# A change to a kernel

A Trainium2 kernel in Tile for eight cores. Each change is traced through the code before it is run; then its result is given, and at the end why.

## The inputs

From the reference program:

~~~python
D_MODEL = 2048
BATCH = 1
SEQ = 512
DEPTH = 1
HEAD_DIM = 128
N_MIX_HEADS = D_MODEL // HEAD_DIM
FOX_HEADS = N_MIX_HEADS // 2
NSA_HEADS = N_MIX_HEADS - FOX_HEADS
NSA_KV_HEADS = 2
NSA_GROUP = NSA_HEADS // NSA_KV_HEADS
N_BRANCH = 3
D_FF = 4 * D_MODEL
ROPE_THETA = 10000.0
Q_BLOCK = 128
CMP_LEN = 32
CMP_STRIDE = 16
CMP_HIDDEN = 2 * HEAD_DIM
SEL_BLOCK = 64
SEL_TOPK = 16
WINDOW = 512
NORM_EPS = 1e-6
ATTN_SCALE = HEAD_DIM ** -0.5
FOX_W = FOX_HEADS * HEAD_DIM
NSA_W = NSA_HEADS * HEAD_DIM
KV_W = NSA_KV_HEADS * HEAD_DIM
IN_SIZES = (FOX_W, FOX_W, FOX_W, FOX_HEADS, NSA_W, KV_W, KV_W, KV_W, KV_W, KV_W, KV_W, N_BRANCH * NSA_HEADS)
D_IN = 3 * FOX_W + FOX_HEADS + NSA_W + 6 * KV_W + N_BRANCH * NSA_HEADS
kernel_name = 'hybrid_fox_nsa_block'
_drawn_inputs = setup_float32
def setup_float32(seed: int = 0) -> dict:
    key = jax.random.key(0)
    ks = jax.random.split(key, 24)
    L = DEPTH
    f32 = jnp.float32
    def nrm(k, shape, scale):
        return jax.random.normal(k, shape, f32) * scale
    return {
        'x': nrm(ks[0], (BATCH, SEQ, D_MODEL), 1.0),
        'c': nrm(ks[1], (BATCH, D_MODEL), 1.0),
        'w_ada': nrm(ks[2], (L, D_MODEL, 6 * D_MODEL), D_MODEL ** -0.5),
        'b_ada': nrm(ks[3], (L, 6 * D_MODEL), 0.02),
        'norm1_g': 1.0 + nrm(ks[4], (L, D_MODEL), 0.05),
        'w_in': nrm(ks[5], (L, D_MODEL, D_IN), D_MODEL ** -0.5),
        'b_forget': jax.random.uniform(ks[6], (L, FOX_HEADS), f32, 1.0, 4.0),
        'fox_q_norm': 1.0 + nrm(ks[7], (L, HEAD_DIM), 0.05),
        'fox_k_norm': 1.0 + nrm(ks[8], (L, HEAD_DIM), 0.05),
        'nsa_q_norm': 1.0 + nrm(ks[9], (L, HEAD_DIM), 0.05),
        'cmp_k_norm': 1.0 + nrm(ks[10], (L, HEAD_DIM), 0.05),
        'slc_k_norm': 1.0 + nrm(ks[11], (L, HEAD_DIM), 0.05),
        'win_k_norm': 1.0 + nrm(ks[12], (L, HEAD_DIM), 0.05),
        'cmp_pe_k': nrm(ks[13], (L, CMP_LEN, HEAD_DIM), 0.2),
        'cmp_w1_k': nrm(ks[14], (L, CMP_LEN * HEAD_DIM, CMP_HIDDEN), (CMP_LEN * HEAD_DIM) ** -0.5),
        'cmp_w2_k': nrm(ks[15], (L, CMP_HIDDEN, HEAD_DIM), CMP_HIDDEN ** -0.5),
        'cmp_pe_v': nrm(ks[16], (L, CMP_LEN, HEAD_DIM), 0.2),
        'cmp_w1_v': nrm(ks[17], (L, CMP_LEN * HEAD_DIM, CMP_HIDDEN), (CMP_LEN * HEAD_DIM) ** -0.5),
        'cmp_w2_v': nrm(ks[18], (L, CMP_HIDDEN, HEAD_DIM), CMP_HIDDEN ** -0.5),
        'w_out': nrm(ks[19], (L, D_MODEL, D_MODEL), D_MODEL ** -0.5),
        'norm2_g': 1.0 + nrm(ks[20], (L, D_MODEL), 0.05),
        'w_up': nrm(ks[21], (L, D_MODEL, D_FF), D_MODEL ** -0.5),
        'w_down': nrm(ks[22], (L, D_FF, D_MODEL), D_FF ** -0.5),
    }
def setup_float32(seed=0):
    import zlib
    import numpy as np
    out = dict(_drawn_inputs(seed))
    spreads = {}
    factors = {'norm1_g': 4.072,
     'fox_q_norm': 8.0,
     'fox_k_norm': 8.0,
     'nsa_q_norm': 8.0,
     'cmp_k_norm': 8.0,
     'slc_k_norm': 8.0,
     'win_k_norm': 8.0,
     'cmp_pe_k': 8.0,
     'cmp_pe_v': 4.72,
     'norm2_g': 2.743}
    for name, (base, spread) in spreads.items():
        noise = np.random.default_rng([zlib.crc32(name.encode()), seed]).standard_normal(out[name].shape)
        drawn = base * np.exp(spread * noise) if base else spread * noise
        out[name] = jnp.asarray(drawn.astype(out[name].dtype))
    for name, factor in factors.items():
        out[name] = (out[name] * factor).astype(out[name].dtype)
    return out
def setup_inputs():
    return {k: jnp.asarray(v).astype(jnp.bfloat16) for k, v in setup_float32(0).items()}
~~~

## The kernel

This version passes the check below. Parts that the changes do not touch are left out, as marked.

~~~python
import contextlib
import numpy as np
import concourse.tile as tile
from concourse import mybir
import concourse.bass as bass
BF = mybir.dt.bfloat16
F32 = mybir.dt.float32
HF = mybir.dt.float16
A = mybir.AluOpType
AF = mybir.ActivationFunctionType
X = mybir.AxisListType.X
C8 = ("core_a", "core_b", "hbm")
C4 = ("core_b", "hbm")
G8 = [list(range(8))]
EPS = 1e-6
NEG = -1e30
def input_shard_spec():
    return {
        "w_out": (None, None, C8),
        "w_up": (None, None, C8),
        "w_down": (None, None, C8),
        "cmp_w1_k": (None, C4, None),
        "cmp_w1_v": (None, C4, None),
        "cmp_pe_k": (None, C4, None),
        "cmp_pe_v": (None, C4, None),
    }
# ... lines 27 to 49 left out
URGENCY = [
# ... lines 51 to 65 left out
class Plan:
    LAG = {"PE": 0.16, "ACT": 0.16, "DVE": 0.14, "POOL": 0.2, "NET": 0.0, "LOAD": 0.0, "SP": 0.0}
    def __init__(self, rings, urgency=None):
        self.rings, self.ops, self.urgency = rings, [], urgency
    def add(self, eng, cost, fn, *needs, take=(), ends=(), at=0.0):
        engs = eng if isinstance(eng, tuple) else (eng,)
        costs = cost if isinstance(cost, tuple) else (cost,)
        take = [take] if isinstance(take, str) else list(take or ())
        ends = [(len(self.ops), take[0]) if e == "self" else e if isinstance(e, tuple) else (e, self.ops[e]["take"][0]) for e in ends]
        self.ops.append(dict(eng=engs, cost=costs, fn=fn, many=isinstance(eng, tuple), needs=[n for n in needs if n is not None],
                             take=take, ends=ends, at=at))
        return len(self.ops) - 1
    def longest(self):
        rank = [0.0] * len(self.ops)
        for i in reversed(range(len(self.ops))):
            o = self.ops[i]
            rank[i] += min(o["cost"]) + self.LAG[o["eng"][0]]
            for d in o["needs"]:
                rank[d] = max(rank[d], rank[i])
        return rank
# ... lines 86 to 121 left out
def kernel(tc, ins, outs):
    nc = tc.nc
    MM = nc.tensor.matmul
    TR = nc.tensor.transpose
    ACT = nc.scalar.activation
    CP = nc.scalar.copy
    V = nc.vector
    E = mybir.EngineType
# ... lines 130 to 133 left out
    SYNC = mybir.DependencyInfo(mybir.DependencyClass.Sync, mybir.DependencyReason.DATA)
    SOON = mybir.DependencyInfo(mybir.DependencyClass.NoSync, mybir.DependencyReason.DATA)
    def behind(op, after):
        tc.add_manual_dep(op.ins, after.ins.name, SOON, reason="an exchange is not over before this")
        return op
    def gate(dma, after):
        tc.add_manual_dep(dma.ins, after.ins.name, SYNC, reason="keeps the load behind the exchange")
        return dma
    with tc.sbuf_pool(name="sb", bufs=1) as P, \
            tc.sbuf_pool(name="rot", bufs=3) as RT, \
            tc.tile_pool(name="ps", bufs=1, space=bass.MemoryType.PSUM) as PS, \
            contextlib.ExitStack() as stack:
        ALL = {E.PE, E.Activation, E.DVE, E.SP, E.Pool}
        stack.enter_context(tc.manual_schedule(engines=ALL))
        def sb(shape, dt, name, tag=None):
            return P.tile(shape, dt, name=name, tag=tag or name)
        def score(shape=(128, 512), dt=F32):
            return PS.tile(list(shape), dt, name="big", tag="big", bufs=2)
        def held(shape=(128, 512), dt=F32):
            return PS.tile(list(shape), dt, name="held", tag="held", bufs=2)
        turn = [0]
        def big(shape=(128, 512), dt=F32):
            turn[0] += 1
            return (score if turn[0] % 2 else held)(shape, dt)
        def trp(shape=(128, 512), dt=BF):
            return PS.tile(list(shape), dt, name="trp", tag="trp", bufs=2)
        def smp(shape=(128, 512), dt=F32):
            return PS.tile(list(shape), dt, name="smp", tag="smp", bufs=2)
        tick = sb([128, 8], F32, "tick")
        ticks = [0]
        def gather(dst, src, then=None):
            with tc.collective(replica_groups=G8, shared_outs=[dst], sems=1) as cc:
                n = cc.remote_dma_broadcast_einops(dst, src, remote_sem=cc.sems[0], repeat="R p f -> S p R f")
                if then is not None:
                    ticks[0] += 1
                    then(nc.gpsimd.memset(tick[:, ticks[0]:ticks[0] + 1], 0.0))
                cc.wait_inc(cc.sems[0], n, acquire=[dst])
# ... lines 171 to 175 left out
        def ada_tile(name):
            return P.tile([128, 8448], BF, name=name, tag="ada", bufs=2)
        def ada_view(t):
            return t[:, 0:8192].rearrange("p (k f) -> p k f", k=16)
        def load_ada(t, blocks, kk, after=None):
            for i, b in enumerate(blocks):
                d = dma(out=t[:, kk * 8:kk * 8 + 8, i * 256:(i + 1) * 256],
                        in_=w_ada[:, kk * 8:kk * 8 + 8, bass.ds(pid * 256 + b * 2048, 256)])
                if after is not None:
                    gate(d, after)
# ... lines 186 to 216 left out
        def load_wtm(q, i):
            k2, (lo, n, col) = slice(4 * q, 4 * q + 4), wtm_cols[i]
            return dma(out=wtm[:, k2, lo:lo + n], in_=w_in[:, k2, bass.ds(col, n)])
# ... lines 220 to 246 left out
        def mod_cols(w, halves=(0, 1), ps=None, ms=range(4)):
            if ps is None:
                ps = smp([128, 2, 4])
            for kh in halves:
                for m in ms:
                    for k in range(8 * kh, 8 * kh + 8):
                        MM(ps[:, kh, m:m + 1], lhsT=w[:, k, m * 128:(m + 1) * 128], rhs=cT[:, k:k + 1], start=(k % 8 == 0), stop=(k % 8 == 7))
            return ps
        def add_bias(out, ps, m, b):
            V.tensor_tensor(out, ps[:, 0, m:m + 2], bT[:, b, :], A.add)
            return V.tensor_tensor(out, ps[:, 1, m:m + 2], out, A.add)
# ... lines 258 to 261 left out
        def xsum(a, mid=2048):
            ACT(junk[:, 0:mid], xt[:, a, 0:mid], AF.Square, accum_out=ss1[:, a:a + 1])
            if mid < 2048:
                V.tensor_tensor_reduce(junk[:, mid:2048], xt[:, a, mid:2048], xt[:, a, mid:2048], 1.0 / 2048, EPS, A.mult, A.add, ssb[:, a:a + 1])
            ACT(rstd1[:, a:a + 1], ss1[:, a:a + 1], AF.Ln, scale=1.0 / 2048, bias=epst[:] if mid == 2048 else ssb[:, a:a + 1])
            ACT(rstd1[:, a:a + 1], rstd1[:, a:a + 1], AF.Exp, scale=-0.5)
        def xscale(a):
            V.tensor_scalar(xt[:, a, :].bitcast(HF), xt[:, a, :], rstd1[:, a:a + 1], None, A.mult)
        def xtrans(a, bank, on_act=(), groups=range(4), later=False):
            left = []
            for kg in groups:
                pt = bank(dt=HF)
                for kk in range(4):
                    k = 4 * kg + kk
                    TR(pt[:, kk * 128:(kk + 1) * 128], xt[:, a, k * 128:(k + 1) * 128].bitcast(HF), idh[:])
                def drain(kg=kg, pt=pt):
                    (CP if kg in on_act else V.tensor_copy)(
                        hT[:, 4 * kg:4 * kg + 4, a * 128:(a + 1) * 128], pt[:].rearrange("p (k t) -> p k t", k=4))
                left.append(drain) if later else drain()
            return left
        idle = smp()
        def warm(n, to=None):
            for _ in range(n):
                to = idle[:] if to is None else to
                MM(to, lhsT=ident, rhs=tb[:, 0:to.shape[-1]], start=True, stop=True)
        xsum(0)
        cc_ = sb([128, 16], F32, "cc_")
        scT = sb([128, 16], F32, "scT")
        cT = sb([128, 16], HF, "cT")
        pt = trp([128, 128])
        TR(pt[:, 0:16], vca[:], ident[0:16, 0:16])
        V.tensor_copy(cc_[:], pt[:, 0:16])
        ACT(scT[:], cc_[:], AF.Exp, scale=-1.0)
        V.tensor_scalar(scT[:], scT[:], 1.0, None, A.add)
        V.reciprocal(scT[:], scT[:])
        V.tensor_tensor(cT[:], scT[:], cc_[:], A.mult)
        xscale(0)
        xsum(1)
        xscale(1)
        xtrans(0, big)
        warm(2)
        ps = mod_cols(ada1, (0,))
        warm(2)
        xtrans(1, big, (1, 3))
        bT = sb([128, 6, 2], F32, "bT")
        g1T = sb([128, 16], F32, "g1T")
        pt = trp([128, 128])
        TR(pt[:, 0:28], vcb[:], ident[0:28, 0:28])
        V.tensor_copy(bT[:], pt[:, 0:12].rearrange("p (h b) -> p b h", h=2))
        V.tensor_copy(g1T[:], pt[:, 12:28])
        warm(2)
        mod_cols(ada1, (1,), ps)
        warm(7)
        xsum(2, 1536)
        add_bias(pay[:, 0:2], ps, 0, 0)
# ... lines 317 to 320 left out
        xsum(3)
        x2 = xtrans(2, trp, (), (0, 1), True) + xtrans(2, smp, (2, 3), (2, 3), True)
        gate(load_wtm(0, 2), pay_op)
        for q in range(1, 4):
# ... lines 325 to 330 left out
        dma(out=tf[:], in_=tf_d[:, :])
        rope = sb([128, 1024], HF, "rope")
        cosT, sinT = rope[:, 0:512], rope[:, 512:1024]
        dma(out=rope[:], in_=rope_d[:, :])
        w2 = sb([128, 2, 2, 128], BF, "w2")
# ... lines 336 to 345 left out
        a1 = sb([128, 8, 2], F32, "a1")
        V.scalar_tensor_tensor(a1[:], evm[:, :, 2:4], 1.0, g1T[:].rearrange("p (r h) -> p r h", h=2), A.add, A.mult)
        wz = evm[:, :, 4:36].bitcast(BF).rearrange("p r (h c) -> p r h c", h=2)
        def zcols(q):
            to = wtm[:, 4 * q:4 * q + 4, :].rearrange("p (r h) f -> p r h f", h=2)
            V.tensor_copy(to[:, :, :, 320:321], wz[:, 2 * q:2 * q + 2, :, bass.ds(pid, 1)])
            V.tensor_copy(to[:, :, :, 321:324], wz[:, 2 * q:2 * q + 2, :, bass.ds(pid * 3 + 8, 3)])
        def affine(k, lo, hi, on_act=False):
            sc, sh, z = a1[:, k // 2, k % 2:k % 2 + 1], evm[:, k // 2, k % 2:k % 2 + 1], hT[:, k, lo:hi]
            if on_act:
                ACT(z, z, AF.Identity, scale=sc, bias=sh)
            else:
                V.tensor_scalar(z, z, sc, sh, A.mult, A.add)
        ptm = [big([128, 324]) for _ in range(4)]
        def proj(k, a):
            MM(ptm[a][:], lhsT=hT[:, k, a * 128:(a + 1) * 128], rhs=wtm[:, k, :], start=(k == 0), stop=(k == 15))
# ... lines 362 to 372 left out
        for k in range(4, 8):
# ... lines 374 to 377 left out
            if k == 5:
                x3 = xtrans(3, trp, (), (0, 1), True)
        for drain in x3:
            drain()
# ... lines 382 to 392 left out
        for k in range(12, 16):
            affine(k, 0, 512)
        kvs = sb([128, 4, 192], HF, "kvs", tag="kvs")
        fv = sb([128, 4, 128], BF, "fv")
        zz = sb([128, 4, 4], F32, "zz")
        kv_out = []
        for a in range(4):
# ... lines 400 to 403 left out
            if a > 0:
                b = a - 1
                (V.tensor_copy if b % 2 else CP)(fv[:, b, :], ptm[b][:, 192:320])
        kva = sb([128, 8, 768], HF, "kva", tag="K")
        gather(kva[:], kvs[:].rearrange("p a f -> p (a f)"))
        V.tensor_copy(fv[:, 3, :], ptm[3][:, 192:320])
# ... lines 410 to 416 left out
        qg = sb([128, 2], F32, "qg")
        sq_d = float(128 ** -0.5)
        class Head:
            def __init__(self, name, ps, gain):
                self.ps, self.gain = ps, gain
                self.o = sb([128, 512], HF, name)
            def square(self):
                self.sq = RT.tile([128, 512], BF, name="sq", bufs=3)
                ACT(self.sq[:], self.ps[:], AF.Square)
            def total(self):
                self.pn = smp()
                MM(self.pn[:], lhsT=ones[:], rhs=self.sq[:], start=True, stop=True)
            def root(self):
                self.rs = RT.tile([128, 512], F32, name="rs", bufs=2)
                ACT(self.rs[:], self.pn[:], AF.Ln, scale=1.0 / 128, bias=epst[:])
                ACT(self.rs[:], self.rs[:], AF.Exp, scale=-0.5)
            def scaled(self):
                V.scalar_tensor_tensor(self.o[:], self.ps[:], self.gain, self.rs[:], A.mult, A.mult)
            def rotate(self):
                self.pr = smp()
                MM(self.pr[:], lhsT=rot, rhs=self.o[:], start=True, stop=True)
            def roped(self, out):
                t1 = RT.tile([128, 512], HF, name="t1", bufs=2)
                t2 = RT.tile([128, 512], HF, name="t2", bufs=2)
                V.tensor_tensor(t2[:], self.o[:], cosT, A.mult)
                V.tensor_tensor(t1[:], self.pr[:], sinT, A.mult)
                V.tensor_tensor(out, t1[:], t2[:], A.add)
        def fm(ps, blk, lo, hi):
            for k in range(lo, hi):
                MM(ps[:], lhsT=wfm[:, k, blk * 128:(blk + 1) * 128], rhs=hT[:, k, :], start=(k == 0), stop=(k == 15))
        pt = trp([128, 128])
        TR(pt[:, 0:24], vcc[:], ident[0:24, 0:24])
        V.tensor_copy(vcT[:], pt[:, 0:24])
        V.tensor_scalar(qg[:, 0:1], vcT[:, 0:1], sq_d, None, A.mult)
        V.tensor_scalar(qg[:, 1:2], vcT[:, 2:3], sq_d, None, A.mult)
        fkg, ckg, skg, wkg, g2T = vcT[:, 1:2], vcT[:, 3:4], vcT[:, 4:5], vcT[:, 5:6], vcT[:, 6:8]
        plan = Plan({"big": 2, "held": 2, "trp": 2, "smp": 2, "sq": 3, "rs": 2, "pr": 4, "pT": 4}, URGENCY)
        op = plan.add
        mm = lambda n: 0.263 * n / 512 + 0.004
        vread = lambda w: 0.065 + w / 960
        act = lambda w: 0.052 + w / 1200
        half16 = lambda w: 0.069 + w / 3840
        zf = sb([128, 4], F32, "zf")
        lf = sb([128, 4], F32, "lf")
        ab = sb([128, 4], F32, "ab")
        gts = sb([128, 4, 3], F32, "gts")
        ncm = sb([128, 4], F32, "ncm")
        negc = sb([65, 512], BF, "negc")
        t = {}
        z1 = op("DVE", .01, lambda: None)
        g1 = op("ACT", .1, lambda: ACT(gts[:], zz[:, :, 1:4], AF.Exp, scale=-1.0), z1)
        g2 = op("DVE", .08, lambda: V.tensor_scalar(gts[:], gts[:], 1.0, None, A.add), g1)
        gates = op("DVE", .15, lambda: V.reciprocal(gts[:], gts[:]), g2)
        f1 = op("DVE", .13, lambda: V.tensor_scalar(zf[:], zz[:, :, 0], bfg[:], None, A.add), z1)
        f2 = op("DVE", .07, lambda: V.tensor_scalar(ab[:], zf[:], -1.0, None, A.mult), f1)
        f3 = op("DVE", .07, lambda: V.tensor_tensor(ab[:], ab[:], zf[:], A.max), f2)
        f4 = op("ACT", .1, lambda: ACT(ab[:], ab[:], AF.Exp, scale=-1.0), f3)
        f5 = op("ACT", .19, lambda: ACT(ab[:], ab[:], AF.Ln, bias=onesf[:, 0:1]), f4)
        f6 = op("DVE", .07, lambda: V.tensor_scalar(zf[:], zf[:], 0.0, None, A.min), f3)
        f7 = op("DVE", .07, lambda: V.tensor_tensor(lf[:], zf[:], ab[:], A.subtract), f5, f6)
        lp = sb([128, 4], F32, "lp")
        def l_sum():
            V.memset(lp[:, 0:1], 0.0)
            V.tensor_copy(lp[:, 1:2], lf[:, 0:1])
            V.tensor_tensor(lp[:, 2:3], lf[:, 0:1], lf[:, 1:2], A.add)
            V.tensor_tensor(lp[:, 3:4], lp[:, 2:3], lf[:, 2:3], A.add)
        def c_mm():
            t["c"] = pc = smp([128, 4])
            MM(pc[:], lhsT=tri, rhs=lf[:], start=True, stop=False)
            MM(pc[:], lhsT=onesf[:], rhs=lp[:], start=False, stop=True)
        l0 = op("DVE", .4, l_sum, f7)
        c0 = op("PE", .5, c_mm, l0, take="smp")
        cl = op("DVE", .07, lambda: V.tensor_scalar(ncm[:], t["c"][:], -1.0, None, A.mult), c0, ends=[c0])
        for i in range(3):
            cl = op("DVE", .07, lambda i=i: V.tensor_copy(c3[:, :, 32 * i], ncm[:]), cl)
            if i < 2:
                cl = op("DVE", .07, lambda i=i: V.tensor_tensor(ncm[:], ncm[:], c3[:, :, 32 * i], A.subtract), cl)
        def r_mm():
            t["r"] = smp([65, 512])
            for a in range(4):
                MM(t["r"][:, a * 128:(a + 1) * 128], lhsT=c3[:, a, :], rhs=ident, start=True, stop=True)
        r0 = op("PE", .28, r_mm, cl, take="smp")
        neg = op("ACT", .48, lambda: CP(negc[:], t["r"][:]), r0, ends=[r0])
        nqr = sb([128, 512], HF, "nqr")
        krs = sb([128, 512], HF, "krs")
        krw = sb([128, 512], HF, "krw")
        def fm_ops(hd, name, blk, gain, after=None, arrive=0.0):
            first = None
            for k in range(0, 16, 2):
                def go(k=k):
                    if k == 0:
                        hd[name] = Head(name, held(), gain)
                    fm(hd[name].ps, blk, k, k + 2)
                after = op("PE", 2 * mm(512), go, after, take="held" if k == 0 else None, at=arrive)
                first = after if first is None else first
            return first, after
        def norm_ops(hd, name, first, last):
            a = op("ACT", .478, lambda: hd[name].square(), last, take="sq")
            b = op("PE", mm(512), lambda: hd[name].total(), a, take="smp", ends=[a])
            c = op("ACT", 1.25, lambda: hd[name].root(), b, ends=[b], take="rs")
            return op("DVE", .663, lambda: hd[name].scaled(), c, ends=[first, c])
        def rope_ops(hd, name, out, done):
            a = op("PE", mm(512), lambda: hd[name].rotate(), done, take="smp")
            b = op("DVE", 1.4, lambda: hd[name].roped(out), a, ends=[a])
            return b
        H = {}
        nq_first, nq_last = fm_ops(H, "nqT", 0, qg[:, 1:2])
        nq_done = norm_ops(H, "nqT", nq_first, nq_last)
        nq_rope = rope_ops(H, "nqT", nqr[:], nq_done)
        fq_first, fq_last = fm_ops(H, "fqT", 1, qg[:, 0:1], nq_last)
        fq_done = norm_ops(H, "fqT", fq_first, fq_last)
        fk_first, fk_last = fm_ops(H, "fkT", 2, fkg, fq_last, 12.5)
        fk_done = norm_ops(H, "fkT", fk_first, fk_last)
        ksr = sb([128, 4, 128], HF, "ksr")
        kwr = sb([128, 4, 128], HF, "kwr")
        kcv = sb([128, 2, 4, 128], HF, "kcv")
        vslc = sb([128, 4, 128], HF, "vslc")
        vwin = sb([128, 4, 128], HF, "vwin")
        slot = lambda j: kva[:, bass.ds(grp * 4 + j, 1), :].rearrange("p o (a f) -> p (o a) f", f=192)
        xb = sb([128, 2, 8, 31], HF, "xb")
        def t4(pt, src):
            for a in range(4):
                TR(pt[:, a * 128:(a + 1) * 128], src[:, a, :], idh[:])
        def shifted(i):
            V.tensor_tensor(xb[:, i], kcT[:, i, bass.ds(jq * 8, 496)].rearrange("p (n b) -> p b n", b=16)[:, 0:8, :],
                            vcT[:, 8 + 8 * i:16 + 8 * i].unsqueeze(2).broadcast_to([128, 8, 31]), A.add)
        def pool_values():
            nc.gpsimd.tensor_copy(vslc[:], slot(3)[:, :, 0:128])
            nc.gpsimd.tensor_copy(vwin[:, :, 0:64], slot(2)[:, :, 128:192])
            nc.gpsimd.tensor_copy(vwin[:, :, 64:128], slot(3)[:, :, 128:192])
        kv = op("NET", 5.4, lambda: None)
        vals_in = op("POOL", 1.5, pool_values, kv)
        xbs = []
        for i in range(2):
            a = op("DVE", .2, lambda i=i: V.tensor_copy(kcv[:, i], slot(i)[:, :, 0:128]), kv)
            def tr(i=i):
                t["kc", i] = trp(dt=HF)
                t4(t["kc", i], kcv[:, i])
            b = op("PE", .28, tr, a, take="trp")
            c = op(("ACT", "DVE"), (.478, .331), lambda e, i=i: (CP if e == "ACT" else V.tensor_copy)(kcT[:, i, 0:512], t["kc", i][:]), b, ends=[b])
            xbs.append(op("DVE", .327, lambda i=i: shifted(i), c))
        a1_ = op("DVE", .2, lambda: V.tensor_copy(ksr[:], slot(2)[:, :, 0:128]), kv)
        a2_ = op("DVE", .14, lambda: V.tensor_copy(kwr[:, :, 0:64], slot(0)[:, :, 128:192]), kv)
        a2_ = op("DVE", .14, lambda: V.tensor_copy(kwr[:, :, 64:128], slot(1)[:, :, 128:192]), a2_)
        def k_ops(name, src, gain, out, dep):
            def tr():
                H[name] = Head(name, trp(dt=HF), gain)
                t4(H[name].ps, src)
            b = op("PE", .28, tr, dep, take="trp")
            return rope_ops(H, name, out, norm_ops(H, name, b, b))
        ks_rope = k_ops("ksT", ksr, skg, krs[:], a1_)
        kw_rope = k_ops("kwT", kwr, wkg, krw[:], a2_)
        hid = sb([128, 124], F32, "hid")
        hida = sb([128, 8, 124], F32, "hida", tag="t4a")
        def h_mm():
            t["h"] = ph = smp([128, 4, 31])
            for i in range(2):
                for h in range(2):
                    for l in range(8):
                        MM(ph[:, 2 * i + h, :], lhsT=w1[:, i, l, h * 128:(h + 1) * 128], rhs=xb[:, i, l, :], start=(l == 0), stop=(l == 7))
        h0 = op("PE", .8, h_mm, *xbs, take="smp", at=9.7)
        def h_out():
            t["hid"] = CP(hid[:], t["h"][:].rearrange("p a n -> p (a n)"))
        h1 = op("ACT", .154, h_out, h0, ends=[h0])
        ada2 = ada_view(ada_tile("ada2"))
        ada3 = ada_view(ada_tile("ada3"))
# ... lines 583 to 585 left out
        def loads_one(o_):
            load_ada(ada2, (2, 4), 0, o_)
            load_ada(ada2, (2, 4), 1)
            dma(out=wo[:], in_=ins["w_out"][0].rearrange("(k p) f -> p k f", p=128))
            load_ada(ada3, (3, 5), 0)
            load_ada(ada3, (3, 5), 1)
            up_load(0, None)
        def up_load(n, o_):
            lo, kk = 256 * (n // 2), 8 * (n % 2)
            d = dma(out=wu[:, kk:kk + 8, lo:lo + 256], in_=wuv[:, kk:kk + 8, lo:lo + 256])
            if o_ is not None:
                gate(d, o_)
        pieces = [(1, 2), (3,), (4, 5), (6, 7)]
        def up_next(o_):
            for n in pieces.pop(0):
                up_load(n, o_)
        h2_ = op("NET", 2.9, lambda: gather(hida[:], hid[:], loads_one), h1)
        ada2_in = op("LOAD", 8.5, lambda: None, h2_)
        wo_in = op("LOAD", 3.2, lambda: None, ada2_in)
        ada3_in = op("LOAD", 6.4, lambda: None, wo_in)
        hs = sb([128, 128], F32, "hs", tag="hs4")[:, 0:124]
        he = sb([128, 124], F32, "he", tag="hid")
        hb = sb([128, 4, 31], HF, "hb")
        a = op("DVE", .585, lambda: V.tensor_reduce(hs, hida[:, bass.ds(grp * 4, 4), :].rearrange("p r n -> p n r"), X, A.add), h2_)
        b = op("ACT", .2, lambda: ACT(he[:], hs, AF.Exp, scale=-1.0), a)
        b = op("DVE", .133, lambda: V.tensor_scalar(he[:], he[:], 1.0, None, A.add), b)
        b = op("DVE", .844, lambda: V.reciprocal(he[:], he[:]), b)
        hb_op = op("DVE", .2, lambda: V.tensor_tensor(hb[:].rearrange("p a n -> p (a n)"), hs, he[:], A.mult), b)
        def k_mm():
            t["k"] = pk = smp([128, 3, 128])
            for h in range(2):
                MM(pk[:, 0, 0:31], lhsT=w2[:, 0, h, :], rhs=hb[:, h, :], start=(h == 0), stop=(h == 1))
            for h in range(2):
                MM(pk[0:31, 1, :], lhsT=hb[:, 2 + h, :], rhs=w2[:, 1, h, :], start=(h == 0), stop=(h == 1))
        csq = sb([128, 31], BF, "csq")
        crs = sb([128, 31], F32, "crs")
        k0 = op("PE", .2, k_mm, hb_op, take="smp")
        k1 = op("ACT", .08, lambda: ACT(csq[:], t["k"][:, 0, 0:31], AF.Square), k0)
        vc_op = op("DVE", .2, lambda: V.tensor_copy(vcm[0:31, :], t["k"][0:31, 1, :]), k0)
        k2 = op("PE", .03, lambda: MM(t["k"][:, 2, 0:31], lhsT=ones[:], rhs=csq[:], start=True, stop=True), k1, vc_op)
        def k_root():
            ACT(crs[:], t["k"][:, 2, 0:31], AF.Ln, scale=1.0 / 128, bias=epst[:])
            ACT(crs[:], crs[:], AF.Exp, scale=-0.5)
        k3 = op("ACT", .45, k_root, k2)
        k4 = op("DVE", .16, lambda: V.scalar_tensor_tensor(kcm[:, 0:31], t["k"][:, 0, 0:31], ckg, crs[:], A.mult, A.mult), k3, ends=[k0])
        sums = sb([128, 16], F32, "sums")
        nmax = sb([128, 16], F32, "nmax")
# ... lines 633 to 642 left out
        def s_mm():
            t["s"] = Sc = smp([128, 4, 32])
            for i in range(4):
                MM(Sc[:, i, :], lhsT=H["nqT"].o[:, i * 128:(i + 1) * 128], rhs=kcm[:], start=True, stop=False)
                MM(Sc[:, i, :], lhsT=ident, rhs=kmask[:, i, :], start=False, stop=True)
        s0 = op("PE", .2, s_mm, k4, nq_done, take="smp")
        s1 = op("DVE", .2, lambda: V.tensor_reduce(nmc, t["s"][:], X, A.max, negate=True), s0)
        s2 = op("DVE", .07, lambda: V.tensor_scalar(nmc, nmc, 1e20, None, A.min), s1)
        s3 = op("DVE", .2, lambda: V.tensor_tensor(sc[:], t["s"][:], bc(nmc), A.add), s2, ends=[s0])
        s4 = op("ACT", .2, lambda: ACT(prc[:], sc[:], AF.Exp), s3)
        s5 = op("DVE", .2, lambda: V.tensor_reduce(smc, prc[:], X, A.add), s4)
        s6 = op("DVE", .07, lambda: V.tensor_scalar(smc, smc, 1e-30, None, A.max), s5)
        s7 = op("DVE", .09, lambda: V.reciprocal(smc, smc), s6)
        s8 = op("DVE", .07, lambda: V.tensor_tensor(smc, smc, gts[:, :, 0], A.mult), s7, gates)
        s9 = op("DVE", .2, lambda: V.tensor_tensor(prc[:], prc[:], bc(smc), A.mult), s8)
        def p_tr():
            t["p"] = trp()
            for i in range(4):
                TR(t["p"][0:32, i * 128:(i + 1) * 128], prc[:, i, :], ident)
        s10 = op("PE", .25, p_tr, s9, take="trp")
        s11 = op("ACT", .478, lambda: CP(pTc[:], t["p"][0:32, :]), s10, ends=[s10])
        done = {}
        sent = {}
        def into(half, pieces):
            for lo, lhsT, rhs in pieces:
                left[half] -= 1
                MM(bank[half][:, lo:lo + 128], lhsT=lhsT, rhs=rhs, start=(half not in opened), stop=(left[half] == 0))
                opened.add(half)
        opened = set()
        left = {0: 3 * 3 + 2, 1: 3 * 7 + 2}
        fox_in = {}
        def task(kind, i):
            W, c, half = (i + 1) * 128, "swf".index(kind) * 4 + i, i // 2
            nm, sm = nmax[:, c:c + 1], sums[:, c:c + 1]
            lo = (0 if kind == "f" else 256) + 128 * (i % 2)
            st = {}
            def scores():
                qT, kT, st["v"] = {"f": (H["fqT"].o if kind == "f" else None, H["fkT"].o if kind == "f" else None, fv),
                                   "s": (nqr, krs, vslc), "w": (nqr, krw, vwin)}[kind]
                st["S"] = S = score((128, 512))
                MM(S[:, 0:W], lhsT=qT[:, i * 128:(i + 1) * 128], rhs=kT[:, 0:W], start=True, stop=False)
                if kind == "f":
                    MM(S[:, 0:W], lhsT=ones[0:65, :], rhs=negc[:, 0:W], start=False, stop=False)
                MM(S[:, i * 128:W], lhsT=ident, rhs=cmask, start=False, stop=True)
            deps = {"f": (fq_done, fk_done, neg), "s": (nq_rope, ks_rope), "w": (nq_rope, kw_rope)}[kind]
            a = op("PE", mm(W) * (2 if kind == "f" else 1) + .07, scores, *deps, take="big")
            b = op("DVE", vread(W), lambda: V.tensor_reduce(nm, st["S"][:, 0:W], X, A.max, negate=True), a)
            def expo():
                st["p"] = RT.tile([128, 512], BF, name="pr", bufs=4)
                ACT(st["p"][:, 0:W], st["S"][:, 0:W], AF.Exp, bias=nm, accum_out=sm)
            d = op("ACT", act(W) + .19, expo, b, ends=[a], take="pr")
            e = op("DVE", .07, lambda: V.tensor_scalar(sm, sm, 1e-30, None, A.max), d)
            f = op("DVE", .08, lambda: V.reciprocal(sm, sm), e)
            def weigh():
                p = st["p"][:, 0:W]
                if kind == "f":
                    V.tensor_scalar(p, p, sm, None, A.mult)
                else:
                    g = {"s": 1, "w": 2}[kind]
                    V.tensor_scalar(p, p, sm, gts[:, i, g:g + 1], A.mult, A.mult)
            g = op("DVE", .13 + W / 2700, weigh, f, gates)
            def turn():
                st["pt"] = trp()
                for kt in range(i + 1):
                    TR(st["pt"][:, kt * 128:(kt + 1) * 128], st["p"][:, kt * 128:(kt + 1) * 128], ident)
            h = op("PE", .067 * (i + 1), turn, g, take="trp", ends=[d])
            def drain(e):
                st["pT"] = RT.tile([128, 512], BF, name="pT", bufs=4)
                (CP if e == "ACT" else V.tensor_copy)(st["pT"][:, 0:W], st["pt"][:, 0:W])
            j = op(("ACT", "DVE"), (act(W), .065 + W / 1900), drain, h, ends=[h], take="pT")
            def values():
                if half not in bank:
                    bank[half] = held()
                into(half, [(lo, st["v"][:, kt, :], st["pT"][:, kt * 128:(kt + 1) * 128]) for kt in range(i + 1)])
            fresh = half not in alloc
            k = op("PE", mm(128) * (i + 1), values, j, vals_in if kind != "f" else None, fk_first if fresh else alloc[half],
                   alloc[0] if fresh and half else None, take="held" if fresh else None, ends=[j])
            if fresh:
                alloc[half] = k
            outs_of[half].append(k)
        def cmp_values(half):
            into(half, [(256 + 128 * (i % 2), vcm[:], pTc[:, i * 128:(i + 1) * 128]) for i in range(2 * half, 2 * half + 2)])
        def send(half):
            a = op("DVE", .33, lambda: V.tensor_copy(oown[:, half, 0:256], bank[half][:, 0:256]), *outs_of[half])
            def second():
                done[half] = CP(oown[:, half, 256:512], bank[half][:, 256:512])
            b = op("ACT", .27, second, *outs_of[half])
            e = op("DVE", .01, lambda: None, a, b, ends=[alloc[half]])
            c = op("NET", 4.0, lambda: gather(oall[:, half], oown[:, half, :], up_next), e)
            return c
        for half in range(2):
            for kind in "swf":
                for i in (2 * half, 2 * half + 1):
                    task(kind, i)
            outs_of[half].append(op("PE", .15, lambda half=half: cmp_values(half), s11, vc_op, alloc[half]))
            sent[half] = send(half)
        xTo = sb([128, 2, 512], F32, "xTo")
        m2 = sb([128, 4], F32, "m2")
        a2 = sb([128, 2], F32, "a2")
        def mod_ops(key, w, dep):
            first = last = None
            for kh in range(2):
                for m in (0, 2):
                    def go(kh=kh, m=m, new=first is None):
                        if new:
                            t[key + "w"] = smp()
                            t[key] = t[key + "w"][:, 0:8].rearrange("p (a b) -> p a b", a=2)
                        warm(1, t[key + "w"][:, 128:512])
                        mod_cols(w, (kh,), t[key], (m, m + 1))
                    last = op("PE", .68, go, dep, last, take="smp" if first is None else None)
                    first = last if first is None else first
            return first, last
        def mod_out():
            add_bias(m2[:, 0:2], t["m"], 0, 2)
            add_bias(m2[:, 2:4], t["m"], 2, 4)
            V.scalar_tensor_tensor(a2[:], m2[:, 2:4], 1.0, g2T, A.add, A.mult)
        a, b = mod_ops("m", ada2, ada2_in)
        mod2 = op("DVE", .8, mod_out, b, ends=[a])
        gate2 = sb([128, 2], F32, "gate2")
        gate2B = sb([128, 256], F32, "gate2B")
        dsg = sb([128, 2, 128], F32, "dsg", tag="ds_")
        def three_out():
            for h in range(2):
                V.tensor_tensor(m3[:, h:h + 1], t["n"][:, 0, h:h + 1], bT[:, 3, h:h + 1], A.add)
                V.tensor_tensor(h2o[:, 0, 258 * h + 256:258 * h + 257], t["n"][:, 1, h:h + 1], m3[:, h:h + 1], A.add)
            add_bias(gate2[:], t["n"], 2, 5)
        def gate_out():
            for h in range(2):
                V.tensor_scalar(dsg[:, h, :], identf, gate2[:, h:h + 1], None, A.mult)
        def gate_row():
            t["g"] = smp([128, 256])
            for h in range(2):
                MM(t["g"][:, h * 128:(h + 1) * 128], lhsT=onesf[:], rhs=dsg[:, h, :], start=True, stop=True)
        m3 = sb([128, 2], F32, "m3")
        a, b = mod_ops("n", ada3, ada3_in)
        mod3 = op("DVE", .8, three_out, b, ends=[a])
        a = op("DVE", .4, gate_out, mod3)
        row_op = a = op("PE", .54, gate_row, a, take="smp")
        op("ACT", .27, lambda: CP(gate2B[:], t["g"][:]), a, ends=[a])
        own = []
        for h in range(2):
            def tr(h=h):
                t["x", h] = trp()
                for a in range(4):
                    TR(t["x", h][:, a * 128:(a + 1) * 128], xc[:, a, h * 128:(h + 1) * 128], ident)
            a = op("PE", .28, tr, take="trp", at=14.0)
            own.append(op("ACT", .478, lambda h=h: CP(xTo[:, h, :], t["x", h][:]), a, ends=[a]))
        x2T = sb([128, 2, 512], F32, "x2T", tag="t4b")
        x2q = sb([128, 2, 512], BF, "x2q", tag="j1")
# ... lines 792 to 795 left out
        def wout(half, prev):
            lo = half * 256
            key = "o", half
            last = prev
            first = None
            for h in range(2):
                for k in range(0, 16, 4):
                    def go(h=h, k=k):
                        if h == 0 and k == 0:
                            t[key] = score([128, 2, 256])
                        for kk in range(k, k + 4):
                            o_ = MM(t[key][:, h, :], lhsT=wo[:, kk, h * 128:(h + 1) * 128], rhs=oall[:, half, kk % 8, 256 * (kk // 8):256 * (kk // 8) + 256],
                               start=(kk == 0), stop=(kk == 15))
                    last = op("PE", 4 * mm(256), go, sent[half], wo_in, last, take="big" if first is None else None)
                    first = last if first is None else first
            def x2(h):
                V.scalar_tensor_tensor(x2T[:, h, lo:lo + 256], t[key][:, h, :], m2[:, h:h + 1], xTo[:, h, lo:lo + 256], A.mult, A.add)
            ab = [op("DVE", .4, lambda h=h: x2(h), last, mod2, *own) for h in range(2)]
            sq = [op("ACT", .31, lambda h=h: ACT(x2q[:, h, lo:lo + 256], x2T[:, h, lo:lo + 256], AF.Square), ab[h]) for h in range(2)]
            hh = [op("DVE", .27, lambda h=h: V.tensor_scalar(h2o[:, half, h * 258:h * 258 + 256], x2T[:, h, lo:lo + 256], a2[:, h:h + 1], None, A.mult),
                     ab[h], ends=[first] if h else []) for h in range(2)]
            def tot():
                t["q", half] = pss = smp([128, 2])
                for a in range(2):
                    for h in range(2):
                        MM(pss[:, a:a + 1], lhsT=x2q[:, h, lo + a * 128:lo + (a + 1) * 128], rhs=ones[:, 0:1], start=(h == 0), stop=(h == 1))
            b = op("PE", .1, tot, *sq, take="smp")
            def fin():
                done["w", half] = V.tensor_copy(h2o[:, half, 516:520].bitcast(F32), t["q", half][:])
            c = op("DVE", .07, fin, b, *hh, mod3 if half == 0 else None, ends=[b])
            for a in (2 * half, 2 * half + 1):
                def flip(a=a):
                    t["f", a] = smp([128, 256])
                    for h in range(2):
                        TR(t["f", a][:, h * 128:(h + 1) * 128], x2T[:, h, a * 128:(a + 1) * 128], identf)
                b = op("PE", .27, flip, *ab, take="smp")
                op("ACT", .27, lambda a=a: CP(x2k[:, a, :], t["f", a][:]), b, ends=[b])
            sent["w", half] = op("NET", 4.2, lambda: gather(h2tf[:, half], h2f[:, half, :], up_next), c)
            return last
        for n in range(14):
            op("PE", .27, lambda: warm(1, smp()[:]), take="smp", ends=["self"], at=18.0 + 1.2 * n)
        w_last = wout(0, None)
        wout(1, w_last)
        wd = sb([128, 64, 256], BF, "wd", tag="E")
        wdv = ins["w_down"][0].rearrange("(k p) f -> p k f", p=128)
        uT = sb([128, 2, 2, 1024], BF, "uT", tag="W")
        swc = sb([128, 8], F32, "swc")
        rv2 = sb([128, 4], F32, "rv2")
        stdB = sb([128, 512], F32, "stdB")
        def stds(half):
            ss2 = sb([128, 2], F32, "ss2")
            V.tensor_reduce(ss2[:], h2t[:, half, :, 516:520].bitcast(F32).rearrange("p r a -> p a r"), X, A.add)
            V.tensor_scalar(ss2[:], ss2[:], 1.0 / 2048, EPS, A.mult, A.add)
            V.reciprocal(rv2[:, 2 * half:2 * half + 2], ss2[:])
            return ss2
        def std_roots(ss2):
            std = sb([128, 2], F32, "std")
            ACT(std[:], ss2[:], AF.Ln)
            ACT(std[:], std[:], AF.Exp, scale=0.5)
            return std
        def std_diag(std):
            ds_ = sb([128, 2, 128], F32, "ds_")
            for a in range(2):
                V.tensor_scalar(ds_[:, a, :], identf, std[:, a:a + 1], None, A.mult)
            return ds_
        def std_rows(ds_):
            pst = smp([128, 256])
            for a in range(2):
                MM(pst[:, a * 128:(a + 1) * 128], lhsT=onesf[:], rhs=ds_[:, a, :], start=True, stop=True)
            return pst
        def std_out(half, pst):
            CP(stdB[:, half * 256:half * 256 + 256], pst[:])
        def up(half, m, pu, ks=range(16)):
            n = 257 if half == 0 else 256
            for k in ks:
                o_ = MM(pu[:], lhsT=wu[:, k, m * 128:(m + 1) * 128], rhs=h2t[:, half, k // 2, (k % 2) * 258:(k % 2) * 258 + n], start=(k == 0), stop=(k == 15))
            return o_
        def up_out(half, m, pu):
            lo = half * 256
            if half == 0:
                V.tensor_copy(swc[:, m:m + 1], pu[:, 256:257])
            tmp = RT.tile([128, 256], F32, name="tmp", bufs=2)
            V.scalar_tensor_tensor(tmp[:], stdB[:, lo:lo + 256], swc[:, m:m + 1], pu[:, 0:256], A.mult, A.add)
            V.scalar_tensor_tensor(uT[:, half, m // 4, (m % 4) * 256:(m % 4) * 256 + 256], tmp[:], 0.0, tmp[:], A.max, A.mult)
        keep = {}
        def later(key, fn, *args):
            def go():
                keep[key] = fn(*[keep[x] if isinstance(x, str) else x for x in args])
            return go
        h2A = sent["w", 0]
        b = op("DVE", .5, later("ss", stds, 0), h2A)
        b = op("ACT", .35, later("st", std_roots, "ss"), b)
        b = op("DVE", .3, later("ds", std_diag, "st"), b, row_op)
        p = op("PE", .54, later("ps", std_rows, "ds"), b, take="smp")
        std_op = op("ACT", .27, later("so", std_out, 0, "ps"), p, ends=[p])
        last = h2A
        for m in range(8):
            first = None
            for ks in (range(0, 8), range(8, 16)):
                def go(m=m, ks=ks):
                    if ks[0] == 0:
                        keep[m] = (score if m % 2 else held)([128, 257])
                    keep["o", m] = up(0, m, keep[m], ks)
                last = op("PE", 1.08, go, h2A, last, sent["w", 1] if m > 5 else None,
                          take=("big" if m % 2 else "held") if first is None else None)
                first = last if first is None else first
            op("DVE", .75, lambda m=m: up_out(0, m, keep[m]), last, std_op, ends=[first])
        plan.run()
        for g in range(2):
            for r in range(8):
                k = 8 * r + 4 * g
                gate(dma(out=wd[:, k:k + 4, :], in_=wdv[:, k:k + 4, :]), keep["o", 2])
        def wide(name, tag):
            return sb([128, 8192], BF, name, tag=tag)[:].rearrange("p (r f) -> p r f", r=8)
        ug = {(0, 0): wide("u00", "K"), (0, 1): ada_tile("u01")[:, 0:8192].rearrange("p (r f) -> p r f", r=8)}
        for g in range(2):
            gather(ug[0, g], uT[:, 0, g, :])
        ds_ = std_diag(std_roots(stds(1)))
        wait = []
        for m in range(8):
            pu = big([128, 256])
            up(1, m, pu)
            wait.append((m, pu))
            if m == 1:
                std_out(1, std_rows(ds_))
# ... lines 921 to 930 left out
        for a in range(4):
            half, lo = a // 2, 128 * (a % 2)
            pd = big([128, 256])
            for g in range(2):
                for r in range(8):
# ... lines 936 to 938 left out
            tmp = RT.tile([128, 256], F32, name="tmp", bufs=2)
            V.scalar_tensor_tensor(tmp[:], pd[:], rv2[:, a:a + 1], gate2B[:], A.mult, A.mult)
            y = RT.tile([128, 256], BF, name="y", bufs=2)
            V.tensor_tensor(y[:], tmp[:], x2k[:, a, :], A.add)
            gather(yall[:, a % 2].rearrange("p (r f) -> p r f", r=8), y[:])
            dma(out=outv[:, a, :], in_=yall[:, a % 2])
~~~

## The check

Each version is built for the chip and then run in the instruction-level simulator with its race detector on. The run must end, and the outputs must be finite and agree with the reference within bounds. A version can fail by a data race, a semaphore race, a deadlock, NaN or inf, wrong values, a read of memory that it has not written, or a refusal by the build. The simulator fills memory that was never written with NaN and refuses most reads of bytes that still belong to an earlier tile. Tile gives a tile its slot at its first write; tiles of one tag take their slots in the order in which the code first writes them, while other ready work may be reordered; a deadlock over slots is found when the kernel is built. The race detector takes semaphore waits and drains, with what follows from them, as order. Queue order serves between TensorE's matmuls and transposes, except in the row-tile case below; on another engine it does not order a compute instruction's write after an earlier compute instruction's read, whatever the distance. It also counts as data races, when nothing orders them, two engines on one PSUM bank and 32-partition quadrant, reads included; two matmuls from different row tiles of one tiling mode into one bank and quadrant; and two Pool instructions in which different Q7 cores both read or both write the same 16 partitions, the cores being counted from each operand's start partition. A wait on an engine's compute instruction covers its earlier compute instructions. Most reads of SBUF or PSUM bytes last written under another tensor's name are refused, padding included.

## Change 1, to the kernel above

~~~diff
--- before.py
+++ after.py
@@ -435,12 +435,14 @@
             def rotate(self):
                 self.pr = smp()
                 MM(self.pr[:], lhsT=rot, rhs=self.o[:], start=True, stop=True)
-            def roped(self, out):
-                t1 = RT.tile([128, 512], HF, name="t1", bufs=2)
-                t2 = RT.tile([128, 512], HF, name="t2", bufs=2)
-                V.tensor_tensor(t2[:], self.o[:], cosT, A.mult)
-                V.tensor_tensor(t1[:], self.pr[:], sinT, A.mult)
-                V.tensor_tensor(out, t1[:], t2[:], A.add)
+            def by_cos(self, e):
+                self.t2 = RT.tile([128, 512], HF, name="t2", bufs=2)
+                e.tensor_tensor(self.t2[:], self.o[:], cosT, A.mult)
+            def by_sin(self):
+                self.t1 = RT.tile([128, 512], HF, name="t1", bufs=2)
+                V.tensor_tensor(self.t1[:], self.pr[:], sinT, A.mult)
+            def roped(self, e, out):
+                e.tensor_tensor(out, self.t1[:], self.t2[:], A.add)
         def fm(ps, blk, lo, hi):
             for k in range(lo, hi):
                 MM(ps[:], lhsT=wfm[:, k, blk * 128:(blk + 1) * 128], rhs=hT[:, k, :], start=(k == 0), stop=(k == 15))
@@ -450,12 +452,15 @@
         V.tensor_scalar(qg[:, 0:1], vcT[:, 0:1], sq_d, None, A.mult)
         V.tensor_scalar(qg[:, 1:2], vcT[:, 2:3], sq_d, None, A.mult)
         fkg, ckg, skg, wkg, g2T = vcT[:, 1:2], vcT[:, 3:4], vcT[:, 4:5], vcT[:, 5:6], vcT[:, 6:8]
-        plan = Plan({"big": 2, "held": 2, "trp": 2, "smp": 2, "sq": 3, "rs": 2, "pr": 4, "pT": 4}, URGENCY)
+        plan = Plan({"big": 2, "held": 2, "trp": 2, "smp": 2, "sq": 3, "rs": 2, "t1": 2, "t2": 2, "pr": 4, "pT": 4})
         op = plan.add
         mm = lambda n: 0.263 * n / 512 + 0.004
         vread = lambda w: 0.065 + w / 960
         act = lambda w: 0.052 + w / 1200
         half16 = lambda w: 0.069 + w / 3840
+        COS = .33
+        on = lambda e: V if e == "DVE" else nc.gpsimd
+        either = lambda dve, pool: (("NET", "DVE"), (.01, 9))
         zf = sb([128, 4], F32, "zf")
         lf = sb([128, 4], F32, "lf")
         ab = sb([128, 4], F32, "ab")
@@ -517,8 +522,9 @@
             return op("DVE", .663, lambda: hd[name].scaled(), c, ends=[first, c])
         def rope_ops(hd, name, out, done):
             a = op("PE", mm(512), lambda: hd[name].rotate(), done, take="smp")
-            b = op("DVE", 1.4, lambda: hd[name].roped(out), a, ends=[a])
-            return b
+            b = op("DVE", .67, lambda: hd[name].by_sin(), a, ends=[a], take="t1")
+            c = op(*either(COS, 1.0), lambda e: hd[name].by_cos(on(e)), done, take="t2")
+            return op(*either(COS, 1.0), lambda e: hd[name].roped(on(e), out), b, c, ends=[b, c])
         H = {}
         nq_first, nq_last = fm_ops(H, "nqT", 0, qg[:, 1:2])
         nq_done = norm_ops(H, "nqT", nq_first, nq_last)
@@ -545,7 +551,7 @@
             nc.gpsimd.tensor_copy(vwin[:, :, 0:64], slot(2)[:, :, 128:192])
             nc.gpsimd.tensor_copy(vwin[:, :, 64:128], slot(3)[:, :, 128:192])
         kv = op("NET", 5.4, lambda: None)
-        vals_in = op("POOL", 1.5, pool_values, kv)
+        vals_in = op("NET", 1.7, pool_values, kv)
         xbs = []
         for i in range(2):
             a = op("DVE", .2, lambda i=i: V.tensor_copy(kcv[:, i], slot(i)[:, :, 0:128]), kv)
@@ -693,14 +699,14 @@
             d = op("ACT", act(W) + .19, expo, b, ends=[a], take="pr")
             e = op("DVE", .07, lambda: V.tensor_scalar(sm, sm, 1e-30, None, A.max), d)
             f = op("DVE", .08, lambda: V.reciprocal(sm, sm), e)
-            def weigh():
+            def weigh(e):
                 p = st["p"][:, 0:W]
                 if kind == "f":
-                    V.tensor_scalar(p, p, sm, None, A.mult)
+                    on(e).tensor_scalar(p, p, sm, None, A.mult)
                 else:
                     g = {"s": 1, "w": 2}[kind]
-                    V.tensor_scalar(p, p, sm, gts[:, i, g:g + 1], A.mult, A.mult)
-            g = op("DVE", .13 + W / 2700, weigh, f, gates)
+                    on(e).tensor_scalar(p, p, sm, gts[:, i, g:g + 1], A.mult, A.mult)
+            g = op(*either(.13 + W / 2700, .1 + W / 1000), weigh, f, gates)
             def turn():
                 st["pt"] = trp()
                 for kt in range(i + 1):
@@ -832,8 +838,6 @@
                 op("ACT", .27, lambda a=a: CP(x2k[:, a, :], t["f", a][:]), b, ends=[b])
             sent["w", half] = op("NET", 4.2, lambda: gather(h2tf[:, half], h2f[:, half, :], up_next), c)
             return last
-        for n in range(14):
-            op("PE", .27, lambda: warm(1, smp()[:]), take="smp", ends=["self"], at=18.0 + 1.2 * n)
         w_last = wout(0, None)
         wout(1, w_last)
         wd = sb([128, 64, 256], BF, "wd", tag="E")
@@ -896,7 +900,7 @@
                     if ks[0] == 0:
                         keep[m] = (score if m % 2 else held)([128, 257])
                     keep["o", m] = up(0, m, keep[m], ks)
-                last = op("PE", 1.08, go, h2A, last, sent["w", 1] if m > 5 else None,
+                last = op("PE", 1.08, go, h2A, last, sent["w", 1] if m > 5 else sent[1] if m > 1 else None,
                           take=("big" if m % 2 else "held") if first is None else None)
                 first = last if first is None else first
             op("DVE", .75, lambda m=m: up_out(0, m, keep[m]), last, std_op, ends=[first])
~~~

### Trace

1. The diff, in order.
 - `Head.roped` splits into `by_cos(e)` (writes `t2`, tag "t2", bufs=2), `by_sin()` (writes `t1`, tag "t1", reads a PSUM "smp" tile) and `roped(e, out)`. Shapes stay [128, 512] HF.
 - The `Plan` rings gain "t1": 2 and "t2": 2, and `URGENCY` is no longer passed. `COS`, `on` and `either` are new.
 - `rope_ops` becomes three ops after the rotate instead of one.
 - `vals_in` moves from lane "POOL" to lane "NET".
 - `weigh` takes an engine and may run on `nc.gpsimd`, in place on the "pr" tile.
 - Fourteen warm-up matmuls on "smp" are removed.
 - `up` for m = 2..5 additionally needs `sent[1]`.

2. Call signatures. `either(...)` returns `(("NET","DVE"), (.01, 9))`, and `op(*either(..), fn, *needs)` fills `eng, cost, fn`. The tuple sets `many=True`. Does such an `fn` receive the lane name? The existing `drain(e)` and `lambda e, i=i: (CP if e == "ACT" ...)` rely on exactly that, and all three new functions accept `e`. `on("NET")` gives `nc.gpsimd`; `on("DVE")` gives `V`. Inside `task`, the op index `e` is passed to `f` by value through `add`, and `weigh`'s parameter merely shadows it. `LAG` has a "NET" key, so `longest` works. `run` is left out; `urgency=None` is the printed default.

3. Operand rules for GPSIMD. `by_cos` reads `self.o` (SBUF HF) and `cosT` (SBUF HF) and writes `t2` in SBUF. `roped` reads `t1` and `t2` and writes `nqr`, `krs` or `krw`, all SBUF. `weigh` reads `p` (SBUF bf16) with pointer scalars `sm` and `gts[:, i, g:g+1]`, both F32 in SBUF. The PSUM operand `self.pr` is read only in `by_sin`, which is fixed to `V`. The Trainium skill's PSUM page forbids GpSimd any PSUM operand, and none of these is one.

4. Could Pool instructions conflict across Q7 cores? Every new operand spans 128 partitions from partition 0: `t1`, `t2`, `o`, `rope`, `nqr`, `krs`, `krw`, `pr`, `sums`, `gts`. `pool_values` and the tick memset also start at partition 0. Core k therefore handles partitions 16k to 16k+15 on both sides of each pair, and no two different cores touch one group. Adjacent Pool pairs such as `by_cos` followed by `roped` also stay within one core.

5. Is `t2` written before it is read? The final rope op needs `b, c`, with c writing `self.t2` and b writing `self.t1`, so both attributes and both writes exist before `roped` is emitted. Three ropes (nq, ks, kw) share two slots. The third rope's `t2` write must follow the first's `roped` read: the ring frees "t2" only at `ends=[b, c]`, so the read is emitted first. The reuse wait is Tile's, from tracked WAR dependences, also when both instructions sit on Pool; a tile's release depends on all its accessors. Closed for `t1` too, where the writer is DVE.

6. Can the separate rings lock? Suppose t1 is held by A and B. Two t2 holders among three ropes must include A or B, and that one has both and proceeds to `roped`, which frees both. `by_sin` frees the "smp" slot through `ends=[a]`. If it waits for t1, the t1 holders need only a t2 slot and SBUF data; they need no further PSUM. Thus no ring cycle exists.

7. Pool carries the gathers, each with `cc.wait_inc`. Could a gather sit ahead of a Pool op that the gather depends on? The ops concerned carry explicit needs: `scores` for "s" and "w" needs `nq_rope` and `ks_rope` or `kw_rope`; `turn` needs `g`; `send` needs `outs_of[half]`. Each function is called after its needs, so Pool order is topological. An unrelated weigh behind a gather is only late. The program has no core-dependent branch in the printed lines, so peers queue the gathers alike, and a wait on a peer cannot be crossed by a differently ordered gather.

8. Without `URGENCY`, the order of gathers may change. Does `pieces.pop(0)` still give each `up` its weights? `up_load(0)` comes with `h2_`, then pops give (1,2), (3), (4,5), (6,7) to whichever of send 0, send 1, w0, w1 comes first. m = 0, 1 need n = 0, 1: after h2A at least send 0 and w0 have popped, so yes. m = 2, 3 need n = 2, 3: two pops suffice, yes. m = 4, 5 need n = 4, 5, the third pop. With order send 0, w0, send 1 that comes from send 1, and the new `sent[1] if m > 1` covers it. With order send 0, send 1, w1, w0, h2A covers it. m = 6, 7 need all four, and `sent["w", 1]` implies send 1.

9. "held" ring under the new order. Up m = 0 takes a slot after h2A, possibly before `bank[1]` exists; it ends at its own `up_out`, which needs only `std_op`. Up m = 2 now waits for `sent[1]`, hence for bank 1 being allocated and finished. Both slots cannot be filled by waiters that need bank 1. "big": `wout` holds a slot through `hh[1]`, which needs `mod2` and `own`, neither taking "big". No cycle appears.

10. Shared single-buffer tags under a changed order. `he` reuses "hid" and needs h2_, the reader of `hid`. `ds_` reuses the `dsg` tag and has `row_op` among its needs. `uT` on tag "W" is first written after h2A, which follows every head through the tasks. The slots of `wo` and `wu` are set in left-out lines; no judgement is taken from them. `dma` and `run` are likewise unseen.

11. Removed warm matmuls. Each used `take="smp", ends=["self"]` and wrote a tile nobody read. No need names their indices. The `URGENCY` list, which would have suited the old op numbering, is not consulted.

12. In-place `weigh` on Pool. `p` comes from ACT `expo`, `sm` from the DVE reciprocal `f`, `gts` from `gates`; the op needs `f, gates`, and f follows d. `turn` on PE needs `g`, and "pr" ends there. Tile's tracked RAW dependences give the cross-engine waits. GPSIMD elementwise work computes in fp32 by the Trainium skill's GPSIMD page, so the multiplies keep their precision apart from final rounding.

13. Weighing. No printed line yields a fault. The riskiest new access is the `wu` read in `up` for m = 4, 5 once the gathers may be reordered, and `sent[1] if m > 1` closes it. The remaining risk lies in the unseen planner and the hidden tag sharing under the new emission order. The forecast is that the version will pass.

Verdict before the run: it passes the check (chance of passing: 77 in 100).

### Result

The version passed the check.

## Why change 1 passed

A near version read memory that it had not written, or went out of bounds:

~~~text
concourse.bass_interp.WorkerFailure: Worker process crashed during simulation: 1 (exit code 1), 2 (exit code 1), 3 (exit code 1), 4 (exit code 1), 5 (exit code 1), 6 (exit code 1), 7 (exit code 1), 8 (exit code 1)
Worker 1 raised RuntimeError: Attempt to read data for sbuf tensor wu_565 (id: 68) accessed memory that's potentially conflicting with
- early_a_108 (line 149, id: 9)
(The other workers' errors are in this exception's `raised`, and on stderr.)
~~~

From that version to this one:

~~~diff
--- before.py
+++ after.py
@@ -901,5 +901,5 @@
                         keep[m] = (score if m % 2 else held)([128, 257])
                     keep["o", m] = up(0, m, keep[m], ks)
-                last = op("PE", 1.08, go, h2A, last, sent["w", 1] if m > 5 else None,
+                last = op("PE", 1.08, go, h2A, last, sent["w", 1] if m > 5 else sent[1] if m > 1 else None,
                           take=("big" if m % 2 else "held") if first is None else None)
                 first = last if first is None else first
~~~

The place most likely to break is the read of `wu` in `up`. `up_load(n)` fills columns `256 * (n // 2)` onward, half of the k range per n, so m = 4, 5 need n = 4 and 5. `up_load(0, None)` loads n = 0. After that, each gather that calls `up_next` pops one entry of `pieces`: (1, 2), (3,), (4, 5), (6, 7). The need `h2A` guarantees two pops, those of `sent[0]` and `sent["w", 0]`, which cover n = 0 to 3 and so m = 0 to 3. The third pop must be emitted before m = 4. With `sent[1] if m > 1` as a need, three gathers always precede it. `sent["w", 1]` adds the fourth for m = 6, 7.

The near version had `None` there. Its run read `wu_565` bytes that still conflicted with `early_a_108`, so part of `wu` was read before its load had been written. The message names no m. Two pops cover m = 0 to 3 and `sent["w", 1]` covers m = 6, 7, so the read was one of m = 4, 5, emitted with only two pops done. The kernel before the change also had `None` for m up to 5. There the order came from the plan with `URGENCY`, likely placing the second send early enough; the list and `run` are left out. The deciding rule, that a tile's bytes must be written before they are read, comes from the check and the message.

The trace in hindsight. Step 8 decided it: it counted the pops for each m and found that m = 4, 5 depend on the third, closed by `sent[1] if m > 1`. Step 13 named the same read as the riskiest. Step 7 reasons as if `cc.wait_inc` were a wait standing in Pool's queue, which is wrong: by default it only declares the count that a semaphore will gain and holds no engine, and this core's later reads and writes of the `acquire=` buffer wait for that count. The step's conclusion, that no deadlock arises there, still stands. The remark in step 11 that `URGENCY` "would have suited the old op numbering" is a guess, since the list is left out. Step 10 treats tag "W" without its earlier user in print, and steps 2 and 8 lean on the unprinted `run`. The pass settles, for the simulator, the doubts left open in steps 10 and 13 about hidden tag sharing and the planner's order; it settles nothing about the chip.

To carry over. When a change drops a fixed issue order and loads are emitted from callbacks that pop a list, count for each consumer how many pops its declared needs guarantee, and compare that with the pieces it reads.
